# A change to a kernel

A Trainium2 kernel in raw Bass. Each change is traced through the code before it is run; then its result is given, and at the end why.

## The inputs

From the reference program:

~~~python
D_MODEL = 1024
BATCH = 1
SEQ = 4096
DEPTH = 1
CHUNK = 64
GLA_WIDTH = D_MODEL // 2
GLA_HEADS = 4
GLA_DV = GLA_WIDTH // GLA_HEADS
GLA_DK = GLA_DV // 2
GLA_KW = GLA_HEADS * GLA_DK
GLA_LOWRANK = 16
GLA_GATE_NORM = 16.0
HG_WIDTH = D_MODEL // 2
HG_EXPAND = 128
HG_HEADS = HG_WIDTH // HG_EXPAND
HG_DK = HG_EXPAND
HG_DV = HG_WIDTH // HG_HEADS
IN_WIDTHS = [GLA_KW, GLA_KW, GLA_WIDTH, GLA_WIDTH, GLA_LOWRANK,
             HG_WIDTH, HG_WIDTH, HG_WIDTH, HG_WIDTH, 2 * D_MODEL]
IN_TOTAL = int(sum(IN_WIDTHS))
IN_SPLITS = [int(s) for s in np.cumsum(IN_WIDTHS)[:-1]]
EPS = 1e-6
LB_FLOOR = 1e-30
kernel_name = "hybrid_gla_hgrn2_chunk_causal_adaln"
_drawn_inputs = setup_inputs
def setup_inputs(seed: int = 0) -> dict:
    key = jax.random.key(seed)
    ks = jax.random.split(key, 16)
    D = D_MODEL
    nrm = jax.random.normal
    f32 = jnp.float32
    return {
        "x": nrm(ks[0], (BATCH, SEQ, D), f32),
        "c": nrm(ks[1], (BATCH, D), f32),
        "norm_w": 1.0 + 0.02 * nrm(ks[2], (DEPTH, D), f32),
        "ada_w": nrm(ks[3], (DEPTH, D, 3 * D), f32) * D ** -0.5,
        "ada_b": 0.02 * nrm(ks[4], (DEPTH, 3 * D), f32),
        "w_in": nrm(ks[5], (DEPTH, D, IN_TOTAL), f32) * D ** -0.5,
        "gla_wa2": nrm(ks[6], (DEPTH, GLA_LOWRANK, GLA_KW), f32) * GLA_LOWRANK ** -0.5,
        "gla_ba": 0.1 * nrm(ks[7], (DEPTH, GLA_KW), f32),
        "gla_norm_w": 1.0 + 0.02 * nrm(ks[8], (DEPTH, GLA_DV), f32),
        "hgrn_gamma": nrm(ks[9], (DEPTH, HG_WIDTH), f32),
        "hgrn_norm_w": 1.0 + 0.02 * nrm(ks[10], (DEPTH, HG_DV), f32),
        "merge_b": 0.02 * nrm(ks[11], (DEPTH, 2 * D), f32),
        "w_up_gla": nrm(ks[12], (DEPTH, GLA_WIDTH, D), f32) * GLA_WIDTH ** -0.5,
        "w_up_hgrn": nrm(ks[13], (DEPTH, HG_WIDTH, D), f32) * HG_WIDTH ** -0.5,
        "w_out": nrm(ks[14], (DEPTH, D, D), f32) * D ** -0.5,
        "final_norm_w": 1.0 + 0.02 * nrm(ks[15], (D,), f32),
    }
def setup_inputs(seed=0):
    import zlib
    import numpy as np
    out = dict(_drawn_inputs(seed))
    spreads = {}
    factors = {'norm_w': 4.44,
     'gla_ba': 2.875,
     'gla_norm_w': 8.0,
     'hgrn_norm_w': 8.0,
     'merge_b': 8.0,
     'final_norm_w': 2.846}
    for name, (base, spread) in spreads.items():
        noise = np.random.default_rng([zlib.crc32(name.encode()), seed]).standard_normal(out[name].shape)
        drawn = base * np.exp(spread * noise) if base else spread * noise
        out[name] = __import__('jax').numpy.asarray(drawn.astype(out[name].dtype))
    for name, factor in factors.items():
        out[name] = (out[name] * factor).astype(out[name].dtype)
    return out
~~~

## The kernel

This version passes the check below. Parts that the changes do not touch are left out, as marked.

~~~python
import concourse.bass as bass
from concourse import mybir
from contextlib import ExitStack
P = 128
D = 1024
KT = D // P
T = 512
NT = T // P
CHUNK = 64
NC_BLK = T // CHUNK
LR = 16
GKW = 256
GW = GKW + LR
HEADS = 4
EPS = 1e-6
# ... lines 16 to 32 stand in the diff
            ("s", 0, 0, 0, False), ("s", 1, 0, 1, False), ("s", 0, 1, 0, False)]
B11, B21, T4, T1, T2, B22, T3 = 0, 2, 4, 6, 8, 10, 12
PIECES = 14
BANK_READ = {3: 2, 4: 4, 5: 8, 6: 10}
ADDS = {3: [(1, 0, 0, 0, 0), (1, 1, 1, 0, 0)],
# ... lines 38 to 41 left out
        11: [(1, 0, 0, 1, 9), (1, 1, 1, 1, 10)],
# ... lines 43 to 67 stand in the diff
    return SLOT_W if GK0 <= s < I0 else 1024
class Signal:
    def __init__(self, sem, per, head=0):
        self.sem, self.per, self.head = sem, per, head
    def at(self, b, n):
        return b * self.per + (self.head + n)
def build(nc, x, xt, mod_in, cols, rows, w_stream, ada, out):
# ... lines 75 to 79 left out
    with ctx:
        base = nc.sbuf_base
        top = [(base + 31) // 32 * 32]
        def sb(name, shape, dt, at=None):
            size = 4
            for n in shape[1:]:
                size *= n
            if at is None:
                at = top[0]
                top[0] = (at + size + 31) // 32 * 32
            return nc.alloc_sbuf_tensor_at(name, shape, dt, offset=at)
        def here():
            return top[0]
        def sem(name):
            return ctx.enter_context(nc.semaphore(name))
        def signal(name, per, head=0):
            return Signal(sem(name), per, head)
        h_at = here()
        h_hi = sb("h_hi", [P, KT, T], f32r)
        h_lo = sb("h_lo", [P, KT, T], f32r)
# ... lines 100 to 114 left out
        m_at = here()
# ... lines 116 to 123 left out
        ada_w = [sb(f"ada_w{n}", [P, KT, 512], fp32, at=at)
                 for n, at in enumerate((o_at, o_at + 16384, h_at + 16384, m_at + 16384))]
        mod_row = sb("mod_row", [P, 2 * D], fp32, at=m_at)
        q_at = here()
# ... lines 128 to 134 stand in the diff
        m_raw = sb("m_raw", [P, KT, T], fp32, at=oraw_at)
        w_b = sb("w_b", [P, 4, 1024], fp32, at=oraw_at)
        s_hi = sb("s_hi", [P, KT, T], f32r, at=o_at)
# ... lines 138 to 143 left out
        gates = sb("gates", [P, 2, 2, T], fp32)
# ... lines 145 to 148 left out
        h_tmp = sb("h_tmp", [P, KT, P], fp32)
# ... lines 150 to 163 left out
        cT, norm_w, merge_b, nw = col[:, 0:8], col[:, 8:16], col[:, 16:32], col[:, 32:34]
# ... lines 165 to 181 left out
        A = [bank(f"A{i}") for i in range(4)]
        F = [bank(f"F{i}") for i in range(2)]
        R = [bank(f"R{i}") for i in range(2)]
        F_BANK = F + A[2:4]
        OUT_BANK = [A[0:2], A[2:4], F]
        O_BANK = {4: F[0], 5: F[1], 6: F[1], 7: R[0]}
        Y_BANK = [F[0], F[1], R[0], R[1]]
        OT_BANK = A + R + A[0:2]
# ... lines 190 to 199 stand in the diff
        i_copied = signal("i_copied", 4)
# ... lines 201 to 204 left out
        hq_sig = signal("hq_sig", 4)
# ... lines 206 to 211 stand in the diff
        s_sum, s_hi_done = signal("s_sum", 3), signal("s_hi_done", 4)
# ... lines 213 to 219 stand in the diff
        log_a_ready, la_hi_done, la_split = (signal("log_a_ready", 1), signal("la_hi_done", 1),
# ... lines 221 to 241 left out
        x_sq = signal("x_sq", 4)
# ... lines 243 to 249 left out
        out_stored = signal("out_stored", 64, 64)
# ... lines 251 to 253 left out
        first_x_in = [sem(f"first_x_in{t}") for t in range(NT)]
        first_xf_in = [sem(f"first_xf_in{j}") for j in range(4)]
        ada_in = [[sem(f"ada_in{n}{half}") for half in "ab"] for n in range(6)]
# ... lines 257 to 261 left out
        def wait_tile(eng, b, group, t, s):
# ... lines 263 to 271 stand in the diff
        @block.sync
# ... lines 273 to 279 stand in the diff
                for i, part in ((0, w_hi), (1, w_lo)):
                    sp.dma_start(halves[s - RING, i, :, 0:n],
                                 part[:, s % RING, 0:n].bitcast(fp32)).then_inc(halves_kept[s % RING], 16)
# ... lines 283 to 290 stand in the diff
            def load_first_x(t):
                sp.dma_start(x_first[:, t, :], x[t * P:(t + 1) * P, :]).then_inc(first_x_in[t], 16)
            def load_pair(nb, j, first=False):
                sp.dma_start(pair(j, first), xt[bass.ds(nb * P, P), j * 2 * T:(j + 1) * 2 * T]
                             .rearrange("p (k n) -> p k n", k=2)).then_inc(
                                 first_xf_in[j] if first else xf_in[j % 2].sem, 16)
# ... lines 297 to 331 left out
            def body(b, last, first=False):
                for s in range(SLOTS):
                    if first and s == 0:
                        sp.wait_ge(ada_pe, 4)
                        sp.wait_ge(modT, 4)
                        load_ada(5)
                    if from_raw(b, s):
                        u = USE[b, s]
                        sp.wait_ge(w_split, u + 1)
                        if first and s in KEPT:
# ... lines 342 to 374 stand in the diff
                        store_out(b, -NT)
# ... lines 376 to 379 left out
            sp.wait_ge(out_stored.sem, out_stored.at(NB, 0))
        @block.gpsimd
        def _(pool):
            links = [0]
            def link(ins):
                links[0] += 1
                ins.then_inc(pool_link, 1)
                pool.wait_ge(pool_link, links[0])
# ... lines 388 to 414 left out
            def x_tile(nb, t):
                pool.wait_ge(x_sq.sem, x_sq.at(nb, t + 1))
                inverse_root(x_rs[:, t:t + 1], x_ss[:, t:t + 1], x_rstd)
            for t in range(NT):
                x_tile(0, t)
            head = pw[0]
# ... lines 421 to 434 stand in the diff
                    cols_ = slice(512 * (i % 2), 512 * (i % 2) + 512)
                    done(G(two, two, gate_bc[:, cols_].unsqueeze(1).broadcast_to([P, 2, 512]), ALU.mult))
# ... lines 437 to 445 stand in the diff
                    for i, piece in ((0, B11), (2, B21), (3, B22)):
# ... lines 447 to 453 stand in the diff
                    store(1, T3 + q)
                    done(G(w_b[:, 3, :], w_b[:, 3, :], w_b[:, 0, :], ALU.subtract))
# ... lines 456 to 461 stand in the diff
                early, late = slice(0, T // 2), slice(T // 2, T)
                a, c = m_raw[:, 2 * jp, :], m_raw[:, 2 * jp + 1, :]
                pool.wait_ge(m_split.sem, m_split.at(b, 2 * jp + 2))
                G(c[:, late], a[:, late], c[:, late], ALU.add).then_inc(m_link.sem, 1)
                pool.wait_ge(m_link.sem, m_link.at(b, 3 * jp + 1))
                G(a[:, late], a[:, early], a[:, late], ALU.subtract).then_inc(m_link.sem, 1)
                pool.wait_ge(m_link.sem, m_link.at(b, 3 * jp + 2))
                G(a[:, early], c[:, late], a[:, early], ALU.subtract).then_inc(m_link.sem, 1)
                pool.wait_ge(m_link.sem, m_link.at(b, 3 * jp + 3))
                G(c[:, early], c[:, early], a[:, early], ALU.subtract).then_inc(s_sum.sem, 1)
            def body(b, last, first=False):
                nonlocal pow_base
                pw[0] = 0
# ... lines 475 to 487 stand in the diff
                for t in range(NT):
# ... lines 489 to 493 left out
        def _(act):
            AF = nc.scalar.activation
            link_at = [None, 0, 0]
            def link(ins):
                link_at[1] += 1
                ins.then_inc(act_link, 1)
                act.wait_ge(act_link, link_at[0] * ACT_LINKS + (link_at[2] + link_at[1])
                            if link_at[0] is not None else link_at[1])
            def split_hi(b, s):
# ... lines 503 to 520 stand in the diff
                act.wait_ge(x_scaled.sem, x_scaled.at(nb, j + 1))
                for kk in range(2):
# ... lines 523 to 526 left out
            AF(c_act[:, :], cT, ACT.Sigmoid).then_inc(act_pre, 1)
# ... lines 528 to 547 left out
            def softplus_abs(buf, signals):
                link(AF(buf, buf, ACT.Abs))
                link(AF(buf, buf, ACT.Exp, scale=-1.0))
                AF(buf, buf, ACT.Ln, bias=1.0).then_inc(signals.sem, 1)
            flat = lambda t: t[:, :, :].rearrange("p t n -> p (t n)")
            def y_square(b, t):
                act.wait_ge(y_add.sem, y_add.at(b, ROWS_DONE[t]))
# ... lines 555 to 560 stand in the diff
                else:
                    act.wait_ge(last_sum.sem, last_sum.at(b, 1))
                two = slice(2 * jp, 2 * jp + 2)
                AF(s_hi[:, two, :].rearrange("p k n -> p (k n)"), m_raw[:, two, :].rearrange("p k n -> p (k n)"),
                   ACT.Copy).then_inc(s_hi_done.sem, 1)
            def body(b, last):
                link_at[0], link_at[1] = b, 0
                for s in range(SLOTS):
# ... lines 569 to 581 left out
                    if s == GV0 + 3:
                        for t in range(NT):
                            wait_tile(act, b, 3, t, s)
                            AF(v_g[:, t, :], A[t][:, :], ACT.Copy).then_inc(gv_copied.sem, 1)
                    for fam, at in ((0, GZ0 + 3), (1, HZ0 + 3)):
                        if s == at:
                            if fam:
                                act.wait_ge(og_ready.sem, og_ready.at(b, 4))
                            for t in range(NT):
                                if fam == 0:
# ... lines 592 to 598 stand in the diff
                    if HQ0 <= s < GZ0:
                        n = s - HQ0
# ... lines 601 to 618 stand in the diff
                            s_high(b, jp)
                    if s == OUT0 + 12:
# ... lines 621 to 671 left out
                    for i in range(8):
                        if s == STEP_AT[i] + 1:
# ... lines 674 to 680 stand in the diff
                                for r in range(2):
                                    last_copy = AF(heads[:, :, r, :], F[r][:, 0:GKW].rearrange("p (q n) -> p q n", q=2),
                                                   ACT.Copy)
                                last_copy.then_inc(o_copied.sem, 1)
                            else:
                                AF(o_tm[:, t, 512:1024], O_BANK[i][:, :], ACT.Copy).then_inc(o_copied.sem, 1)
# ... lines 687 to 692 left out
                    for i in range(8):
                        if s == OT_AT[i]:
                            fam, t = divmod(i, 4)
                            act.wait_ge(oT_done.sem, oT_done.at(b, i + 1))
                            src = OT_BANK[i]
                            AF(o_hi[:, 4 * fam:4 * fam + 4, t * P:(t + 1) * P],
                               src[:, :].rearrange("p (a n) -> p a n", a=4), ACT.Copy,
# ... lines 700 to 707 stand in the diff
                            if s == H_HIGH_AT[j]:
# ... lines 709 to 716 left out
        def _(dve):
            V = nc.vector
            link_at = [None, 0, 0]
            def link(ins):
                link_at[1] += 1
                ins.then_inc(dve_link, 1)
                dve.wait_ge(dve_link, link_at[0] * DVE_LINKS + (link_at[2] + link_at[1])
                            if link_at[0] is not None else link_at[1])
# ... lines 725 to 832 left out
            def bank_adds(b, i):
                if i in (3, 6):
                    dve.wait_ge(xy_in[i // 6].sem, xy_in[i // 6].at(b, 32))
                for pair_, tt, t, half, behind in ADDS[i]:
                    if behind:
# ... lines 838 to 843 stand in the diff
                link_at[0], link_at[1] = b, 0
                for s in range(SLOTS):
                    if s in (GZ0 + 3, HZ0 + 3):
                        fam = (s - GZ0) // 4
                        for t in range(NT):
# ... lines 849 to 855 stand in the diff
                        V.scalar_tensor_tensor(out=q_h[:, n, :], in0=F[n % 2][:, :], scalar=float(P) ** -0.5,
                                               in1=gates[:, 0, n % 2, :], op0=ALU.mult,
                                               op1=ALU.mult).then_inc(hq_used.sem, 1)
                    if s in UP_SLOT:
                        j = UP_SLOT[s]
                        dve.wait_ge(mg_used.sem, mg_used.at(b, 2 * j + 2))
# ... lines 862 to 866 left out
                        V.tensor_tensor(m_raw[:, j, :], gates[:, j % 2, 0, :], gates[:, j % 2, 1, :],
                                        ALU.add).then_inc(up_used.sem, 1)
                    if s == SLOTS - 1:
                        bank_adds(b, s - OUT0)
                    to = (b, s + RING) if s + RING < SLOTS else (b + 1, s + RING - SLOTS)
                    if to in USE:
                        split_lo(*to)
                    if first and s in (1, 3):
# ... lines 875 to 884 stand in the diff
                        one_, two_ = m_raw[:, 6, :], m_raw[:, 7, :]
                        for n, (to, x0, x1, op) in enumerate((
# ... lines 887 to 889 left out
                            V.tensor_tensor(to, x0, x1, op).then_inc(sum_link.sem, 1)
# ... lines 891 to 995 left out
                    for i in range(8):
                        if s == OT_AT[i]:
# ... lines 998 to 1000 left out
                            V.scalar_tensor_tensor(
                                out=o_lo[:, 4 * fam:4 * fam + 4, frames],
                                in0=OT_BANK[i][:, :].rearrange("p (a n) -> p a n", a=4),
# ... lines 1004 to 1009 stand in the diff
                        for j in range(4):
                            if s == X_SCALE_AT[j]:
# ... lines 1012 to 1025 left out
        def _(pe):
# ... lines 1027 to 1061 left out
            h_, w_, o_, m_, s_ = (h_hi, h_lo), (w_hi, w_lo), (o_hi, o_lo), (m_hi, m_lo), (s_hi, s_lo)
            def token_major(b, s, part, parts, k_per, width, src, free, free_n=(1, 2, 3, 4), banks=A):
                if s < GK0:
                    pe.wait_ge(h_split.sem, h_split.at(b, s + 1))
                for t in range(NT):
# ... lines 1067 to 1071 left out
                    for kk in range(k_per):
                        k = part * k_per + kk
                        for n, (ia, iw) in enumerate(PASSES):
                            last = mm(banks[t][:, 0:width], src[ia][:, k, t * P:(t + 1) * P],
# ... lines 1076 to 1082 stand in the diff
                for k in range(KT):
# ... lines 1084 to 1095 stand in the diff
                    pe.wait_ge(halves_in[s % RING], 32 * (kept_nth(b, s) + 1))
# ... lines 1097 to 1109 left out
                elif s < GZ0:
# ... lines 1111 to 1115 left out
                    feature_major(b, s, F[n % 2])
                elif s < HZ0:
# ... lines 1118 to 1123 stand in the diff
                        pe.wait_ge(o_copied.sem, o_copied.at(b, (5, 7)[g]))
                    else:
                        pe.wait_ge(mg_used.sem, mg_used.at(b, 2 * j + g - 1))
                    feature_major(b, s, F[g])
                elif s in UP_SLOT:
                    j = UP_SLOT[s]
                    if j == 0:
# ... lines 1131 to 1136 stand in the diff
                                kk = 4 * g + k
# ... lines 1138 to 1144 stand in the diff
                    if q == 0 and n < 2:
                        pe.wait_ge(up_used.sem, up_used.at(b, 7 + n))
                    if n < 2:
                        pe.wait_ge(m_split.sem, m_split.at(b, 4 * q + 3 + n))
                    if n == 2 and q == 0:
                        pe.wait_ge(mg_used.sem, mg_used.at(b, 16))
# ... lines 1151 to 1154 left out
                    src = m_ if kind == "m" else s_
                    for tt in range(2):
                        at = half * (T // 2) + tt * P
                        for kk in range(2):
                            for n_, (ia, iw) in enumerate(PASSES):
                                last = mm(OUT_BANK[pair_][tt][:, :], src[ia][:, 2 * (2 * q + kk) + f, at:at + P],
# ... lines 1161 to 1167 stand in the diff
                    pe.wait_ge(a_ready.sem, a_ready.at(b, 1))
# ... lines 1169 to 1284 left out
    at, part = 0, {}
    for name, width in (("gq", 256), ("gk", 256), ("gv", 512), ("gz", 512), ("lr", 16), ("hq", 512),
                        ("hf", 512), ("hi", 512), ("hz", 512), ("mg", 2048)):
        part[name] = w[:, at:at + width]
# ... lines 1289 to 1333 left out
~~~

## The check

Each version is built for the chip and then run in the instruction-level simulator with its race detector on. The run must end, and the outputs must be finite and agree with the reference within bounds. A version can fail by a data race, a semaphore race, a deadlock, NaN or inf, wrong values, a read of memory that it has not written, or a refusal by the build. The simulator fills memory that was never written with NaN and refuses most reads of bytes that still belong to an earlier tile. The race detector takes semaphore waits and drains, with what follows from them, as order. Queue order serves between TensorE's matmuls and transposes, except in the row-tile case below; on another engine it does not order a compute instruction's write after an earlier compute instruction's read, whatever the distance. It also counts as data races, when nothing orders them, two engines on one PSUM bank and 32-partition quadrant, reads included; two matmuls from different row tiles of one tiling mode into one bank and quadrant; and two Pool instructions in which different Q7 cores both read or both write the same 16 partitions, the cores being counted from each operand's start partition. A wait on an engine's compute instruction covers its earlier compute instructions. Most reads of SBUF or PSUM bytes last written under another tensor's name are refused, padding included.

## Change 1, to the kernel above

~~~diff
--- before.py
+++ after.py
@@ -16,17 +16,16 @@
 RAW, RING = 4, 3
 SLOT_W = 4 * GW
 F0, GK0, I0, GV0, GQ0, HQ0, GZ0, HZ0, MG0 = 0, 4, 6, 10, 14, 16, 20, 24, 28
-MG_SLOT, UP_SLOT, _s = {}, {}, MG0
-for _j in range(KT):
-    for _g in range(2):
-        MG_SLOT[_s] = (_j, _g)
-        _s += 1
-    if _j >= 1:
-        UP_SLOT[_s] = _j - 1
-        _s += 1
-UP_SLOT[_s] = KT - 1
-_s += 1
-OUT0 = _s
+PAIR_AT = [28, 34, 43, 52]
+UP_SLOT = {32: 0, 33: 1, 41: 2, 42: 3, 50: 4, 51: 5, 59: 6, 60: 7}
+MG_SLOT = {28: (0, 0), 29: (0, 1), 30: (1, 0), 31: (1, 1)}
+SEVEN = {}
+for _p in range(1, 4):
+    for _i, _at in enumerate((0, 2, 3, 5)):
+        MG_SLOT[PAIR_AT[_p] + _at] = (2 * _p + _i // 2, _i % 2)
+    for _n in range(7):
+        SEVEN[PAIR_AT[_p] + _n] = (_p, _n)
+OUT0 = 61
 SLOTS = OUT0 + 14
 FEAT = [0, 4, 1, 5, 2, 6, 3, 7]
 PRODUCTS = [("m", 0, 0, 0, True), ("m", 1, 0, 1, True), ("m", 1, 1, 2, True), ("s", 1, 1, 1, True),
@@ -43,25 +42,40 @@
         13: [(0, 0, 2, 0, 5), (0, 0, 2, 1, 7), (0, 1, 3, 0, 6), (0, 1, 3, 1, 8)]}
 ROWS_DONE = (11, 12, 14, 16)
 UP_AT = {j: s for s, j in UP_SLOT.items()}
+UP_SPLIT = {s: (5, 6) if j == 6 else (j,) for s, j in UP_SLOT.items() if j != 5}
 MG_AT = {v: s for s, v in MG_SLOT.items()}
 STEP_AT = [GZ0 + i for i in range(8)]
 OG_AT = [24, 24, 25, 26, 28, 28, 29, 29]
 OT_AT = [28, 28, 28, 28, 29, 29, 30, 30]
-XSQ_AT = [40, 40, 43, 44]
-XR_AT = 48
-X_SCALE_AT = [49, 60, 65, 65]
-H_HIGH_AT = [49, 61, 65, 65]
-H_LOW_AT = [50, 62, 65, 65]
-assert SLOTS == 66 and SLOTS % RING == 0
+XSQ_AT = [43, 43, 48, 50]
+XR_AT = 55
+X_SCALE_AT = [58, 69, 74, 74]
+H_HIGH_AT = [58, 70, 74, 74]
+H_LOW_AT = [59, 71, 74, 74]
+assert SLOTS % RING == 0
 BLOCKS = 8
 KEPT = range(RING, OUT0)
+T_OF = {2: 0, 3: 1, 4: 2, 6: 3}
+def seven(b, s):
+    return b > 0 and s in SEVEN
+def empty(b, s):
+    return b == 0 and s in SEVEN and s not in MG_SLOT
 def from_raw(b, s):
-    return b == 0 or s not in KEPT
+    if b == 0:
+        return not empty(b, s)
+    return s not in KEPT or (s in SEVEN and SEVEN[s][1] in T_OF)
 USES = [(b, s) for b in range(BLOCKS) for s in range(SLOTS) if from_raw(b, s)]
 USE = {v: u for u, v in enumerate(USES)}
+DONE, _n = {}, 0
+for _b in range(BLOCKS):
+    for _s in range(SLOTS):
+        _n += not empty(_b, _s)
+        DONE[_b, _s] = _n
+def stored_on(s):
+    return len([n for n in KEPT if n < s and n % RING == s % RING and not empty(0, n)])
 def kept_nth(b, s):
-    per = len([n for n in KEPT if n % RING == s % RING])
-    return (b - 1) * per + (s - RING) // RING
+    ring = [n for n in KEPT if n % RING == s % RING and not from_raw(1, n)]
+    return (b - 1) * len(ring) + ring.index(s)
 ADA_DVE = [5, 5, 6, 6, 8, 8]
 ACT_LINKS, DVE_LINKS = 14, 19
 def slot_width(s):
@@ -128,7 +142,19 @@
         q_h = sb("q_h", [P, HEADS, T], fp32)
         xn = sb("xn", [P, 2, D], fp32, at=q_at)
         xf = sb("xf", [P, 2, 2, T], fp32, at=q_at)
+        qg_at = here()
         q_g = sb("q_g", [P, 2, T], fp32)
+        m_units = [sb(name, [P, 2 * KT, T], dt, at=m_at) for name, dt in (("m_units", fp32), ("m_unitsr", f32r))]
+        def m_unit(dt_, j):
+            return m_units[dt_][:, j:2 * KT:KT, :].rearrange("p a (c n) -> p a c n", c=2)
+        S1, S2, S4, S3 = range(4)
+        S_raw, S_lo = ([sb(f"S1_{n}", [P, 2, 2, 256], dt, at=q_at)[:, :, :, :], sb(f"S2_{n}", [P, 2, 2, 256], dt, at=qg_at)[:, :, :, :],
+                        m_unit(i, 5), sb(f"S3_{n}", [P, 2, 2, 256], dt, at=q_at + 4096)[:, :, :, :]]
+                       for i, (n, dt) in enumerate((("raw", fp32), ("lo", f32r))))
+        def h_quarter(part, f, late):
+            return part[:, 4 * f:4 * f + 4, 256 * late:256 * late + 256].rearrange("p (a c) n -> p a c n", c=2)
+        S_hi = [m_unit(1, 6), m_unit(1, 7), h_quarter(h_hi, 0, 1), h_quarter(h_lo, 0, 1)]
+        m_b = [sb(f"m_b{i}", [P, 2, 512], fp32, at=m_at + at) for i, at in enumerate((8192, 12288, 24576, 28672))]
         oraw_at = here()
         o_tm = sb("o_tm", [P, NT, 2 * 512], fp32)
         x_first = sb("x_first", [P, NT, D], fp32, at=oraw_at)
@@ -190,10 +216,10 @@
         raw_in = [sem(f"raw_in{r}") for r in range(RAW)]
         halves_in = [sem(f"halves_in{r}") for r in range(RING)]
         halves_kept = [sem(f"halves_kept{r}") for r in range(RING)]
-        halves = nc.dram_tensor("halves", [len(KEPT), 2, P, SLOT_W], fp32, kind="Internal").ap()
+        halves = nc.dram_tensor("halves", [OUT0 - RING, 2, P, SLOT_W], fp32, kind="Internal").ap()
         pieces = nc.dram_tensor("pieces", [PIECES, P, 1024], fp32, kind="Internal").ap()
         w_hi_done, w_split = sem("w_hi_done"), sem("w_split")
-        slot_done = signal("slot_done", SLOTS)
+        slot_done = sem("slot_done")
         a_done = signal("a_done", 18)
         f_copied = signal("f_copied", 4)
         gk_copied = signal("gk_copied", 4)
@@ -206,6 +232,12 @@
         hq_used = signal("hq_used", 4)
         mg_used = signal("mg_used", 16, 16)
         up_used = signal("up_used", 8)
+        m_cp, m_add = signal("m_cp", 12, -12), signal("m_add", 12, -12)
+        hs, hs_hi, hs_lo = signal("hs", 8, -8), signal("hs_hi", 4, -4), signal("hs_lo", 4, -4)
+        m_b_in = [sem(f"m_b_in{i}") for i in range(4)]
+        m_b_out = [sem(f"m_b_out{i}") for i in range(4)]
+        m_b_link = sem("m_b_link")
+        m_pieces = nc.dram_tensor("m_pieces", [12, P, 1024], fp32, kind="Internal").ap()
         m_hi_done = signal("m_hi_done", 8)
         m_split = signal("m_split", 8)
         y_add = signal("y_add", 16, 16)
@@ -213,7 +245,8 @@
         s_lo_done = signal("s_lo_done", 4)
         sum_link, last_sum = signal("sum_link", 3), signal("last_sum", 1)
         b_in = [sem(f"b_in{i}") for i in range(4)]
-        pieces_link, pieces_out = sem("pieces_link"), sem("pieces_out")
+        pieces_link = sem("pieces_link")
+        pieces_out = [sem(f"pieces_out{i}") for i in range(4)]
         lrT_done, lrT_copied = signal("lrT_done", 1), signal("lrT_copied", 1)
         y_done, y_added = signal("y_done", 1), signal("y_added", 1)
         g_act = signal("g_act", 1)
@@ -263,9 +296,14 @@
             if t < 3:
                 eng.wait_ge(a_done.sem, a_done.at(b, 3 * group + t + 1))
             else:
-                eng.wait_ge(slot_done.sem, slot_done.at(b, s + 1))
+                eng.wait_ge(slot_done, DONE[b, s])
         def pair(j, first):
             return gates[:, j - 2, :, :] if first and j >= 2 else xf[:, j % 2, :, :]
+        def pieces_kept(eng):
+            for i in range(4):
+                eng.wait_ge(pieces_out[i], 16 * (2 if i == 1 else 4))
+        def mg_banks(p, g):
+            return (F[0], F[1]) if g == 0 else (A[2], A[3]) if p == 3 else (R[0], R[1])
         def xy(t):
             return xy_[t // 2][:, t % 2, :]
         block = ctx.enter_context(nc.Block())
@@ -273,7 +311,14 @@
         def _(sp):
             def load_w(u):
                 s, r = USES[u][1], u % RAW
-                src = pieces[s - OUT0, :, :] if s >= OUT0 else w_stream[s, :, 0:slot_width(s)]
+                b = USES[u][0]
+                if s >= OUT0:
+                    src = pieces[s - OUT0, :, :]
+                elif seven(b, s):
+                    p, n = SEVEN[s]
+                    src = m_pieces[4 * (p - 1) + T_OF[n], :, :]
+                else:
+                    src = w_stream[s, :, 0:slot_width(s)]
                 sp.dma_start(w_raw[:, r, 0:slot_width(s)], src).then_inc(raw_in[r], 16)
             def keep_halves(s):
                 n = slot_width(s)
@@ -283,8 +328,16 @@
             def load_halves(s):
                 n = slot_width(s)
                 for i, part in ((0, w_hi), (1, w_lo)):
-                    sp.dma_start(part[:, s % RING, 0:n].bitcast(fp32),
-                                 halves[s - RING, i, :, 0:n]).then_inc(halves_in[s % RING], 16)
+                    if s in SEVEN:
+                        p, product = SEVEN[s]
+                        at = PAIR_AT[p] + (3 if product == 5 else 0) - RING
+                        f = 0 if product == 0 else 1
+                        sp.dma_start(part[:, s % RING, 0:1024].bitcast(fp32).rearrange("p (g n) -> p g n", g=2),
+                                     halves[at:at + 3:2, i, :, 512 * f:512 * f + 512]
+                                     .rearrange("g p n -> p g n")).then_inc(halves_in[s % RING], 16)
+                    else:
+                        sp.dma_start(part[:, s % RING, 0:n].bitcast(fp32),
+                                     halves[s - RING, i, :, 0:n]).then_inc(halves_in[s % RING], 16)
             def load_x(nb, t):
                 sp.dma_start(xn[:, t % 2, :],
                              x[bass.ds(nb * T + t * P, P), :]).then_inc(xn_in[t % 2].sem, 16)
@@ -342,33 +395,46 @@
                             keep_halves(s)
                         if u + RAW < len(USES):
                             if USES[u + RAW] == (0, OUT0):
-                                sp.wait_ge(pieces_out, PIECES * 16)
+                                pieces_kept(sp)
+                            if USES[u + RAW] == (1, PAIR_AT[1] + 2):
+                                for i in range(4):
+                                    sp.wait_ge(m_b_out[i], 48)
                             load_w(u + RAW)
-                    if not first and s + RING in KEPT:
+                    if not first and s + RING in KEPT and not from_raw(b, s + RING):
                         if (b, s) == (1, 0):
                             for r in range(RING):
-                                sp.wait_ge(halves_kept[r], 32 * len([n for n in KEPT if n % RING == r]))
-                        sp.wait_ge(slot_done.sem, slot_done.at(b, s + 1))
+                                sp.wait_ge(halves_kept[r], 32 * stored_on(OUT0 + (r - OUT0) % RING))
+                        sp.wait_ge(slot_done, DONE[b, s])
                         load_halves(s + RING)
-                    early = 0 if first else 3
-                    if s + early in (37, 38) and not last:
-                        load_x(b + 1, s + early - 37)
-                    if s + early == 43 and not last:
-                        for t in (2, 3):
-                            sp.wait_ge(x_sq.sem, x_sq.at(b + 1, t - 1))
-                            load_x(b + 1, t)
-                    if s + early in (50, 51) and not last:
-                        sp.wait_ge(x_sq.sem, x_sq.at(b + 1, s + early - 47))
-                        load_pair(b + 1, s + early - 50)
-                    if s in (54, 65) and not last:
-                        n = 1 if s == 54 else 2
+                    if first:
+                        if s in (39, 41):
+                            load_x(1, s // 41)
+                        if s == 48:
+                            for t in (2, 3):
+                                sp.wait_ge(x_sq.sem, x_sq.at(1, t - 1))
+                                load_x(1, t)
+                        if s in (59, 60):
+                            sp.wait_ge(x_sq.sem, x_sq.at(1, s - 56))
+                            load_pair(1, s - 59)
+                    elif not last:
+                        if s == 5:
+                            sp.wait_ge(out_stored.sem, out_stored.at(b, 0))
+                            for t in range(NT):
+                                sp.dma_start(x_first[:, t, :], x[bass.ds((b + 1) * T + t * P, P), :]).then_inc(
+                                    first_x_in[t], 16)
+                        if s in (55, 58):
+                            sp.wait_ge(x_sq.sem, x_sq.at(b + 1, 4))
+                            sp.wait_ge(slot_done, DONE[b, s])
+                            load_pair(b + 1, s // 58)
+                    if s in (63, 74) and not last:
+                        n = 1 if s == 63 else 2
                         sp.wait_ge(h_split.sem, h_split.at(b + 1, n))
                         load_pair(b + 1, n + 1)
-                    if s in (54, 56):
-                        if s == 54:
+                    if s in (63, 65):
+                        if s == 63:
                             sp.wait_ge(up_used.sem, up_used.at(b, 8))
-                        for t in (0, 1) if s == 54 else (2, 3):
-                            if s == 56:
+                        for t in (0, 1) if s == 63 else (2, 3):
+                            if s == 65:
                                 sp.wait_ge(s_lo_done.sem, s_lo_done.at(b, t - 1))
                             sp.dma_start(xy(t), x[bass.ds(b * T + t * P, P), :]).then_inc(xy_in[t // 2].sem, 16)
                     if s == 2 and not first:
@@ -421,14 +487,14 @@
             PER = 8 + 2 * NT
             def out_pieces():
                 G = nc.gpsimd.tensor_tensor
-                steps, stored = [0], [0]
+                steps, stored = [0], [0] * 4
                 def done(ins):
                     steps[0] += 1
                     ins.then_inc(pieces_link, 1)
                     pool.wait_ge(pieces_link, steps[0])
                 def store(i, piece):
-                    stored[0] += 1
-                    pool.dma_start(pieces[piece, :, :], w_b[:, i, :]).then_inc(pieces_out, 16)
+                    stored[i] += 1
+                    pool.dma_start(pieces[piece, :, :], w_b[:, i, :]).then_inc(pieces_out[i], 16)
                 def gated(i, q):
                     pool.wait_ge(b_in[i], 16 * (q + 1))
                     two = w_b[:, i, :].rearrange("p (k n) -> p k n", k=2)
@@ -437,9 +503,9 @@
                 for q in range(2):
                     if q == 0:
                         pool.wait_ge(ada_pe, 5)
-                    else:
-                        pool.wait_ge(pieces_out, 16 * stored[0])
                     for i, part in ((0, 0), (2, 2), (3, 6), (1, 4)):
+                        if q:
+                            pool.wait_ge(pieces_out[i], 16 * stored[i])
                         pool.dma_start(w_b[:, i, :], w_stream[OUT0 + part + q, :, 0:1024]).then_inc(b_in[i], 16)
                     if q == 0:
                         pool.wait_ge(mg_used.sem, 16)
@@ -447,7 +513,8 @@
                         gated(i, q)
                         store(i, piece + q)
                     gated(1, q)
-                    pool.wait_ge(pieces_out, 16 * stored[0])
+                    for i in (0, 2, 3):
+                        pool.wait_ge(pieces_out[i], 16 * stored[i])
                     done(G(w_b[:, 0, :], w_b[:, 1, :], w_b[:, 0, :], ALU.subtract))
                     store(0, T1 + q)
                     done(G(w_b[:, 1, :], w_b[:, 3, :], w_b[:, 1, :], ALU.subtract))
@@ -456,6 +523,25 @@
                     store(3, T2 + q)
                     done(G(w_b[:, 2, :], w_b[:, 2, :], w_b[:, 3, :], ALU.subtract))
                     store(2, T4 + q)
+            def merge_pieces():
+                G = nc.gpsimd.tensor_tensor
+                pool.wait_ge(slot_done, DONE[0, 28])
+                for p in range(1, 4):
+                    for i, (to, f) in enumerate(((0, 0), (3, 0), (0, 1), (3, 1))):
+                        if p > 1:
+                            pool.wait_ge(m_b_out[i], 16 * (p - 1))
+                        at = PAIR_AT[p] + to
+                        pool.dma_start(m_b[i][:, :, :], w_stream[at:at + 3:2, :, 512 * f:512 * f + 512]
+                                       .rearrange("g p n -> p g n")).then_inc(m_b_in[i], 16)
+                    for n, (to, x0, x1, piece) in enumerate(((0, 1, 0, 1), (1, 3, 1, 3), (3, 3, 0, 2), (2, 2, 3, 0))):
+                        for i in (0, 1) if n == 0 else (3,) if n == 1 else (2,) if n == 3 else ():
+                            pool.wait_ge(m_b_in[i], 16 * p)
+                        if n:
+                            pool.wait_ge(m_b_link, 4 * (p - 1) + n)
+                        G(m_b[to][:, :, :], m_b[x0][:, :, :], m_b[x1][:, :, :], ALU.subtract).then_inc(m_b_link, 1)
+                        pool.wait_ge(m_b_link, 4 * (p - 1) + n + 1)
+                        pool.dma_start(m_pieces[4 * (p - 1) + piece, :, :].rearrange("p (g n) -> p g n", g=2),
+                                       m_b[to][:, :, :]).then_inc(m_b_out[to], 16)
             m_link = signal("m_link", 9)
             def m_sums(b, jp):
                 G = nc.gpsimd.tensor_tensor
@@ -475,13 +561,18 @@
                 pow_base = lambda n: b * PER + (head + n)
                 if first:
                     out_pieces()
+                elif not last:
+                    for t in range(NT):
+                        x_tile(b + 1, t)
                 for i in range(8):
                     fam, t = divmod(i, 4)
                     pool.wait_ge(ssq_done.sem, ssq_done.at(b, i + 1))
                     inverse_root(rstd[:, fam, 4 * t:4 * t + 4], ssq[:, fam, 4 * t:4 * t + 4], rstd_ready)
+                if first:
+                    merge_pieces()
                 m_sums(b, 0)
                 m_sums(b, 1)
-                if not last:
+                if first:
                     for t in range(NT):
                         x_tile(b + 1, t)
                 m_sums(b, 2)
@@ -503,18 +594,18 @@
                 u = USE[b, s]
                 r = u % RAW
                 act.wait_ge(raw_in[r], 16 * (u // RAW + 1))
-                if b == 0 and s - RING in KEPT:
-                    act.wait_ge(halves_kept[s % RING], 32 * (s // RING - 1))
+                if b == 0 and stored_on(s):
+                    act.wait_ge(halves_kept[s % RING], 32 * stored_on(s))
                 n = slot_width(s)
                 AF(w_hi[:, s % RING, 0:n], w_raw[:, r, 0:n], ACT.Copy).then_inc(w_hi_done, 1)
             def x_square(nb, t, first=False):
-                if first:
-                    act.wait_ge(first_x_in[t], 16)
+                if nb != 1:
+                    act.wait_ge(first_x_in[t], 16 * max(nb, 1))
                 else:
                     act.wait_ge(xn_in[t % 2].sem, xn_in[t % 2].at(nb, (t // 2 + 1) * 16))
                 if t:
                     act.wait_ge(x_sq.sem, x_sq.at(nb, t))
-                link(AF(h_tmp[:, :, :].rearrange("p a n -> p (a n)"), x_first[:, t, :] if first else xn[:, t % 2, :],
+                link(AF(h_tmp[:, :, :].rearrange("p a n -> p (a n)"), xn[:, t % 2, :] if nb == 1 else x_first[:, t, :],
                         ACT.Square, scale=D ** -0.5, accum_out=x_ss[:, t:t + 1]))
                 nc.scalar.activation(small[:, 0:1], x_ss[:, t:t + 1], ACT.Copy).then_inc(x_sq.sem, 1)
             def h_high(nb, j, first=False):
@@ -555,6 +646,24 @@
                 link(AF(h_tmp[:, :, :].rearrange("p a n -> p (a n)"), xy(t), ACT.Square, scale=D ** -0.5,
                         accum_out=y_ss[:, t:t + 1]))
                 nc.scalar.activation(small[:, 1:2], y_ss[:, t:t + 1], ACT.Copy).then_inc(y_sq.sem, 1)
+            def merge_out(b, p, n):
+                halves_ = slice(0, 256), slice(256, 512)
+                ja, jb, c0 = 0, 1, 4 * (p - 1)
+                if n == 1:
+                    act.wait_ge(up_used.sem, up_used.at(b, 2 * p))
+                for at, (j, late, y, half) in {1: (ja, 0, 1, 0), 2: (ja, 1, 1, 1), 3: (jb, 1, 1, 0),
+                                               4: (jb, 0, 0, 0)}.items():
+                    if n == at:
+                        for g in range(2):
+                            last = AF(gates[:, j, g, halves_[late]], mg_banks(p, g)[y][:, halves_[half]], ACT.Copy)
+                        last.then_inc(m_cp.sem, 1)
+                if n == 6:
+                    for j in range(2):
+                        act.wait_ge(m_add.sem, m_add.at(b, c0 + 3 + j))
+                        for g in range(2):
+                            feat = g * KT + FEAT[2 * p + j]
+                            AF(gates[:, j, g, :], gates[:, j, g, :], ACT.Sigmoid,
+                               bias=merge_b[:, feat:feat + 1]).then_inc(mg_used.sem, 1)
             def s_high(b, jp):
                 if jp < 3:
                     act.wait_ge(s_sum.sem, s_sum.at(b, jp + 1))
@@ -592,7 +701,7 @@
                                     act.wait_ge(dS_done.sem, dS_done.at(b, t + 1))
                                 wait_tile(act, b, 4 + fam, t, s)
                                 AF(v_g[:, t, :], A[t][:, :], ACT.Sigmoid).then_inc(z_sig.sem, 1)
-                    act.wait_ge(slot_done.sem, slot_done.at(b, s + 1))
+                    act.wait_ge(slot_done, DONE[b, s])
                     if GQ0 <= s < HQ0:
                         n = s - GQ0
                         AF(q_g[:, n, :], F[n % 2][:, :], ACT.Copy, scale=0.125).then_inc(gq_used.sem, 1)
@@ -601,18 +710,26 @@
                         if n >= 2:
                             act.wait_ge(hq_used.sem, hq_used.at(b, n - 1))
                         AF(gates[:, 0, n % 2, :], F[n % 2][:, :], ACT.Sigmoid).then_inc(hq_sig.sem, 1)
-                    if s in MG_SLOT:
+                    if s in MG_SLOT and not seven(b, s):
                         j, g = MG_SLOT[s]
                         if j >= 2 and g == 0:
-                            act.wait_ge(m_split.sem, m_split.at(b, j - 1))
+                            act.wait_ge(up_used.sem, up_used.at(b, j - 1))
                         AF(gates[:, j % 2, g, :], F[g][:, :], ACT.Sigmoid,
                            bias=merge_b[:, g * KT + FEAT[j]:g * KT + FEAT[j] + 1]).then_inc(mg_used.sem, 1)
                     to = (b, s + RING) if s + RING < SLOTS else (b + 1, s + RING - SLOTS)
                     if to in USE:
                         split_hi(*to)
-                    if s in UP_SLOT:
-                        j = UP_SLOT[s]
+                    if seven(b, s):
+                        merge_out(b, *SEVEN[s])
+                    for i, at in ((S1, 33), (S2, 34), (S4, 35), (S3, 35)):
+                        if b and s == at:
+                            act.wait_ge(hs.sem, hs.at(b, {S1: 5, S2: 7, S4: 8, S3: 6}[i]))
+                            AF(S_hi[i], S_raw[i], ACT.Copy).then_inc(hs_hi.sem, 1)
+                    for j in UP_SPLIT.get(s, ()):
                         act.wait_ge(up_used.sem, up_used.at(b, j + 1))
+                        if b == 0 and j == 4:
+                            for i in range(4):
+                                act.wait_ge(m_b_out[i], 48)
                         AF(m_hi[:, j, :], m_raw[:, j, :], ACT.Copy).then_inc(m_hi_done.sem, 1)
                     for jp, at in ((0, OUT0 - 1), (1, OUT0 - 1), (2, OUT0), (3, OUT0 + 1)):
                         if s == at:
@@ -674,7 +791,9 @@
                             fam, t = divmod(i, 4)
                             if i == 0:
                                 act.wait_ge(out_stored.sem, out_stored.at(b, 0))
-                                act.wait_ge(pieces_out, PIECES * 16)
+                            if b == 0 and i < 4:
+                                act.wait_ge(pieces_out[i], 16 * (2 if i == 1 else 4))
+                                act.wait_ge(pieces_link, 16 if i == 3 else 15)
                             act.wait_ge(o_done.sem, o_done.at(b, i + 1))
                             if fam == 0:
                                 heads = o_tm[:, t, 0:512].rearrange("p (q r n) -> p q r n", q=2, r=2)
@@ -700,8 +819,8 @@
                                scale=nw[:, fam:fam + 1]).then_inc(o_hi_done.sem, 1)
                     if not last:
                         for t in range(NT):
-                            if s == XSQ_AT[t]:
-                                if t == 0:
+                            if s == (8 + t if b else XSQ_AT[t]):
+                                if t == 0 and b == 0:
                                     act.wait_ge(ssq_done.sem, ssq_done.at(b, 8))
                                 x_square(b + 1, t)
                         for j in range(4):
@@ -838,6 +957,30 @@
                         dve.wait_ge(y_add.sem, y_add.at(b, behind))
                     tile = xy(t)[:, half * 512:half * 512 + 512]
                     V.tensor_tensor(tile, tile, OUT_BANK[pair_][tt][:, :], ALU.add).then_inc(y_add.sem, 1)
+            def merge_adds(b, p, n):
+                c0 = 4 * (p - 1)
+                for at, after, j, late, y in ((1, 1, 0, 0, 0), (5, 4, 1, 0, 1), (6, 4, 0, 1, 0), (6, 4, 1, 1, 0)):
+                    if n == at:
+                        dve.wait_ge(m_cp.sem, m_cp.at(b, c0 + after))
+                        for g in range(2):
+                            part = gates[:, j, g, 256 * late:256 * late + 256]
+                            last = V.tensor_tensor(part, part, mg_banks(p, g)[y][:, 0:256], ALU.add)
+                        last.then_inc(m_add.sem, 1)
+            def h_sums(b, s):
+                TT = V.tensor_tensor
+                if s in (30, 31):
+                    for i, f, late in ((S2, 0, 0), (S3, 0, 1)) if s == 30 else ((S1, 1, 1), (S4, 1, 0)):
+                        TT(S_raw[i], h_quarter(h_hi, f, late).bitcast(fp32), h_quarter(h_lo, f, late).bitcast(fp32),
+                           ALU.add).then_inc(hs.sem, 1)
+                for at, n, to, x0, x1, op in ((32, 4, S1, S1, S3, ALU.add), (32, 5, S3, S2, S3, ALU.subtract),
+                                              (33, 6, S2, S1, S2, ALU.subtract), (33, 7, S4, S4, S2, ALU.subtract)):
+                    if s == at:
+                        dve.wait_ge(hs.sem, hs.at(b, n))
+                        TT(S_raw[to], S_raw[x0], S_raw[x1], op).then_inc(hs.sem, 1)
+                for n, (i, at) in enumerate(((S1, 34), (S2, 35), (S4, 36), (S3, 36))):
+                    if s == at:
+                        dve.wait_ge(hs_hi.sem, hs_hi.at(b, n + 1))
+                        TT(S_lo[i], S_raw[i], S_hi[i].bitcast(fp32), ALU.subtract).then_inc(hs_lo.sem, 1)
             def over_tiles(row, n):
                 return row.unsqueeze(1).broadcast_to([P, NT, n])
             def body(b, last, first=False):
@@ -849,7 +992,7 @@
                             dve.wait_ge(z_sig.sem, z_sig.at(b, 4 * fam + t + 1))
                             V.tensor_tensor(v_g[:, t, :], A[t][:, :], v_g[:, t, :],
                                             ALU.mult).then_inc(z_used.sem, 1)
-                    dve.wait_ge(slot_done.sem, slot_done.at(b, s + 1))
+                    dve.wait_ge(slot_done, DONE[b, s])
                     if HQ0 <= s < GZ0:
                         n = s - HQ0
                         dve.wait_ge(hq_sig.sem, hq_sig.at(b, n + 1))
@@ -875,10 +1018,12 @@
                         gate_partial(s // 2)
                     if first and s in (5, 7):
                         gate_column(s // 7)
-                    if s in UP_SLOT:
+                    for j in UP_SPLIT.get(s, ()):
                         dve.wait_ge(m_hi_done.sem, m_hi_done.at(b, j + 1))
                         V.tensor_tensor(m_lo[:, j, :], m_raw[:, j, :], m_hi[:, j, :].bitcast(fp32),
                                         ALU.subtract).then_inc(m_split.sem, 1)
+                    if seven(b, s):
+                        merge_adds(b, *SEVEN[s])
                     if s == OUT0 - 1:
                         dve.wait_ge(m_split.sem, m_split.at(b, 8))
                         early, late = slice(0, T // 2), slice(T // 2, T)
@@ -1004,6 +1149,8 @@
                                 scalar=nw[:, fam:fam + 1],
                                 in1=o_hi[:, 4 * fam:4 * fam + 4, frames].bitcast(fp32),
                                 op0=ALU.mult, op1=ALU.subtract).then_inc(o_split.sem, 1)
+                    if b:
+                        h_sums(b, s)
                     if not last:
                         if s == XR_AT - 1:
                             root_diagonals(b + 1)
@@ -1076,7 +1223,7 @@
                                       w_[iw][:, s % RING, kk * width:(kk + 1) * width],
                                       start=(k == 0 and n == 0), stop=(k == KT - 1 and n == 2))
                     if t == NT - 1:
-                        last.then_inc(slot_done.sem, 1)
+                        last.then_inc(slot_done, 1)
                     elif part == parts - 1:
                         last.then_inc(a_done.sem, 1)
             def feature_major(b, s, dst):
@@ -1084,12 +1231,43 @@
                     for n, (iw, ia) in enumerate(PASSES):
                         last = mm(dst[:, :], w_[iw][:, s % RING, k * P:(k + 1) * P], h_[ia][:, k, :],
                                   start=(k == 0 and n == 0), stop=(k == KT - 1 and n == 2))
-                last.then_inc(slot_done.sem, 1)
+                last.then_inc(slot_done, 1)
+            def merge_seven(b, s, p, n):
+                c0 = 4 * (p - 1)
+                if n == 0:
+                    if p == 1:
+                        pe.wait_ge(mg_used.sem, mg_used.at(b, 4))
+                    else:
+                        pe.wait_ge(m_add.sem, m_add.at(b, c0))
+                    if p == 3:
+                        pe.wait_ge(up_used.sem, up_used.at(b, 6))
+                if n == 4:
+                    pe.wait_ge(m_add.sem, m_add.at(b, c0 + 1))
+                if n in (3, 5, 6):
+                    pe.wait_ge(m_cp.sem, m_cp.at(b, c0 + {3: 2, 5: 3, 6: 4}[n]))
+                of_h = {0: (0, 0), 1: (1, 0), 2: (1, 1)}
+                of_s = {3: S1, 4: S2, 5: S4, 6: S3}
+                if n in of_s:
+                    pe.wait_ge(hs_lo.sem, hs_lo.at(b, of_s[n] + 1))
+                    src = S_hi[of_s[n]], S_lo[of_s[n]]
+                else:
+                    src = h_quarter(h_hi, *of_h[n]), h_quarter(h_lo, *of_h[n])
+                for g in range(2):
+                    at = 256 if n == 2 else 0
+                    dst = mg_banks(p, g)[0 if n in (0, 4, 6) else 1][:, at:at + 256]
+                    for kk in range(4):
+                        for i, (iw, ia) in enumerate(PASSES):
+                            last = mm(dst, w_[iw][:, s % RING, 512 * g + kk * P:512 * g + (kk + 1) * P],
+                                      src[ia][:, kk // 2, kk % 2, :], start=(n < 4 and kk == 0 and i == 0),
+                                      stop=(kk == 3 and i == 2), skip_group_check=True)
+                last.then_inc(slot_done, 1)
             def slot(b, s):
                 if s == 19:
                     pe.wait_ge(a_h_in.sem, a_h_in.at(b, 64))
                     pe.wait_ge(a_g_in.sem, a_g_in.at(b, 64))
                     pe.wait_ge(kexp_g.sem, kexp_g.at(b, 2))
+                if empty(b, s):
+                    return
                 if from_raw(b, s):
                     pe.wait_ge(w_split, USE[b, s] + 1)
                 else:
@@ -1118,6 +1296,8 @@
                     token_major(b, s, s - GZ0, 4, 2, 512, h_, gv_copied)
                 elif s < MG0:
                     token_major(b, s, s - HZ0, 4, 2, 512, h_, z_used)
+                elif seven(b, s):
+                    merge_seven(b, s, *SEVEN[s])
                 elif s in MG_SLOT:
                     j, g = MG_SLOT[s]
                     if j == 0:
@@ -1131,6 +1311,8 @@
                         pe.wait_ge(o_split.sem, o_split.at(b, 8))
                     elif j >= 2:
                         pe.wait_ge(up_used.sem, up_used.at(b, j - 1))
+                    if b and j == 7:
+                        pe.wait_ge(m_add.sem, m_add.at(b, 12))
                     for g in range(2):
                         for k in range(HEADS):
                             for n, (iw, ia) in enumerate(PASSES):
@@ -1138,7 +1320,7 @@
                                 last = mm(A[2 * (j % 2) + g][:, :], w_[iw][:, s % RING, kk * P:(kk + 1) * P],
                                           o_[ia][:, kk, :], start=(k == 0 and n == 0),
                                           stop=(k == HEADS - 1 and n == 2))
-                    last.then_inc(slot_done.sem, 1)
+                    last.then_inc(slot_done, 1)
                 else:
                     n, q = divmod(s - OUT0, 2)
                     kind, f, half, pair_, fresh = PRODUCTS[n]
@@ -1161,7 +1343,7 @@
                                           w_[iw][:, s % RING, kk * 512:(kk + 1) * 512],
                                           start=(fresh and q == 0 and kk == 0 and n_ == 0),
                                           stop=(q == 1 and kk == 1 and n_ == 2), skip_group_check=True)
-                    last.then_inc(slot_done.sem, 1)
+                    last.then_inc(slot_done, 1)
             def increments(b, i):
                 fam, t = divmod(i, 4)
                 if i == 0:
~~~

### Trace

1. Hunks, in order.
   - Slot tables: `PAIR_AT`, `SEVEN`, `UP_SLOT`; OUT0 goes to 61, SLOTS to 75. New `T_OF`, `seven`, `empty`, `DONE`, `stored_on`; `kept_nth` changes.
   - Buffers: `m_units`, `S_raw`, `S_lo`, `S_hi` and `m_b` over m, q and h bytes.
   - Semaphores: `slot_done` becomes plain; `m_cp`, `m_add`, `hs`, `hs_hi`, `hs_lo`, `m_b_*` are new; `pieces_out` is split in four. `mg_banks` is new.
   - SP: `load_w`, `load_halves` and the x and xf loads move.
   - Pool: `out_pieces` waits per buffer; `merge_pieces` is new; `x_tile` moves.
   - ACT: `split_hi` wait, `x_square`, `merge_out`, MG wait, S highs, `UP_SPLIT`, o_tm guards.
   - DVE: `merge_adds`, `h_sums`, `UP_SPLIT`.
   - PE: `merge_seven`, `empty`, an extra wait for up slot j=7.

2. Slots. PAIR_AT 34, 43 and 52 give seven slots each: 34-40, 43-49, 52-58. The up slots are 32, 33, 41, 42, 50, 51, 59, 60. OUT0 = 61, 61 + 14 = 75, and 75 % 3 = 0. In block 0 the empty slots are 35, 38, 40, 44, 47, 49, 53, 56, 58. `DONE` does not rise on them and PE returns without an increment, so waits there ask for a value already due.

3. Is the algebra right? Call the h blocks B11=(f0, early), B12=(f0, late), B21=(f1, early), B22=(f1, late).
   - `h_sums` loads S2=B11, S3=B12, S1=B22, S4=B21. It then forms S1=B22+B12, S3=B11-B12, S2=S1-B11, S4=B21-S2.
   - `merge_pieces` forms T1=Wb0-Wa0, T3=Wb1-Wb0, T2=Wb1-T1 and Wa1-T2=-T4, in pieces 1, 3, 2 and 0, matching T_OF.
   - Products: n0 P1, n1 P2, n2 -P4, n3 P5, n4 P6, n5 P3, n6 P7.
   - a early = P2+P1. a late = -P4+(P1+P6+P7). b late = P5+(P1+P6+P7). b early = (P1+P6)+(P5+P3). These are the Winograd sums, so values are right if ordered.

4. Accumulation bits. Bank index 0 takes n0 with start, then n4 and n6 without: they add. Bank index 1 takes n1, n2 and n3 with start, then n5 without. The n3 start clears the bits of the whole bank, but the Trainium skill's PSUM page says `first_mm` clears bits, not data. n5 covers columns 0:256, whose bits n3 set, so it adds.

5. Names. `S_lo` of S1 to S3 is written and read under its own f32r name. S4 low is written and read through `m_unitsr`, as are the highs of S1 and S2. The highs of S4 and S3 use h_hi and h_lo themselves. No read crosses names in the printed lines.

6. Are the reused bytes free?
   - S4 sits in m units 5, and the highs of S1 and S2 in units 6 and 7. The splits of j=5 and 6 come at slot 59, behind `act.wait_ge(slot_done, DONE[b, s])`; the last reads are n=3, 4, 5 at slots 55, 56, 57. Free.
   - xf pair 0 covers S1 and is loaded at slot 55 after `DONE[b, 55]`, where n=3 ends. Pair 1 covers S3 and waits at 58, where n=6 ends. Both close.
   - The last tenants of q bytes before slot 30 are in left-out lines, so nothing is concluded there.

7. `merge_pieces` loads. For p=2, buffer i waits for `m_b_out[i]` at 16, so its store has read it; Pool also waited on every subtraction through `m_b_link`. Totals reach 48, and SP asks 48 on all four before loading use (1, 36). Ordered.

8. PE against the readers of the merge banks, p=1, b=1, g=0: index 0 is F[0], index 1 is F[1].
   - n=0 (slot 34) writes F[0]; n=1 (slot 35) writes F[1] columns 0:256.
   - ACT in slot 35 waits for `slot_done`, then runs entry `1: (ja, 0, 1, 0)`. It reads F[1][:, 0:256] into gates and raises `m_cp` to c0+1.
   - DVE in slot 35 waits for that value and reads F[0].
   - n=2 (slot 36) writes `at = 256`, bank index 1: F[1][:, 256:512], all partitions.

9. Does anything hold n=2 until ACT's slot 35 read has ended? In `merge_seven`, the n == 0 waits have passed and the n == 4 wait comes later. `if n in (3, 5, 6)` excludes 2, and h quarters take no `hs_lo` wait. The remaining printed wait is `pe.wait_ge(w_split, USE[b, s] + 1)`, as slot 36 is from_raw. That split is issued by `split_hi`/`split_lo` with to = s + RING, in slot 33. It therefore covers ACT only up to slot 33, before the slot 35 read.

10. Could a later link serve? `m_cp` c0+1 is awaited by DVE only. PE first waits on `m_cp` at n=3, value c0+2, which comes after n=2. ACT's wait at n=1 was on PE's slot 35 increment, which orders the read after n=1 but not before n=2. Nothing printed orders the pair.

11. Do disjoint columns save it? The PSUM page says different addresses in one bank and quadrant still collide between TensorE and ScalarE, and the check counts exactly that. The g=1 banks R[1], and A[3] for p=3, meet the same pair. Blocks 1 to 7 each repeat it three times.

12. The other pairs. n=3 waits `m_cp` c0+2, so both bank 1 copies have ended. n=4 waits `m_add` c0+1, so DVE's F[0] read has ended. n=5 waits c0+3 and n=6 waits c0+4. DVE at n=5 reads bank index 1 while PE writes index 0. The next pair's n=0 waits `m_add` at 4(p-1), all four adds. Only n=2 has no such guard.

13. Hang check. ACT's slot 35 wait on `up_used` 2p=2 is met by DVE in slot 33. `m_add` for the sigmoids comes from DVE at n=6 after `m_cp` c0+4, which ACT raised at n=4. No cycle appears. Waits in PE's left-out body lines are not guessed at.

14. Weighing. Arithmetic, names and buffer reuse close. The n=2 matmuls of each pair write the bank that ACT is reading for n=1, with no printed wait between them. It is first met in block 1, slots 35 and 36, on every schedule as an unordered pair. The forecast is a data race reported on a PSUM bank.

Verdict before the run: it fails with a data race (chance of passing: 7 in 100).

### Result

The version failed with a data race.

~~~text
PsumBankConflict: PSUM bank conflict (core 0): Activation READ(F1) and the earlier PE WRITE(F1) both use PSUM bank 5, partitions 0-31, and nothing orders them: the earlier instruction is PE instruction #2796 and engine Activation is only synchronized with PE instructions through #2784.
Prior Instruction I-14134 :  PE Matmult out=[dt.float32@F1_set+256:[[512, 128], [1, 256]]] in=[dt.float32r@h_hi_49_set+3840:[[4096, 128], [1, 256]], dt.float32r@w_lo_53_set+384:[[3264, 128], [1, 128]]] start_tensor_calc=False stop_tensor_calc=True tile_size=(128, 128) tile_position=(0, 0) 
Current Instruction I-3769 : ACT Activation wait:S[up_used]>=10 out=[dt.float32@gates_105_set:[[2048, 128], [1, 256]]] in=[dt.float32@F1_set:[[512, 128], [1, 256]], 0, 1, 0] func=ActivationFunctionType.Copy 
~~~

## Trying a fix

Step 9 found this fault. The message's PE write to `F1_set+256` is n=2, g=0; the Activation read, waiting `up_used` at 10 = 8 + 2, is block 1's p=1, n=1 copy. PE needs `m_cp` c0+1 before n=2, which covers every pair's g=0 and g=1 banks.

~~~diff
--- before.py
+++ after.py
@@ -1244,6 +1244,6 @@
                 if n == 4:
                     pe.wait_ge(m_add.sem, m_add.at(b, c0 + 1))
-                if n in (3, 5, 6):
-                    pe.wait_ge(m_cp.sem, m_cp.at(b, c0 + {3: 2, 5: 3, 6: 4}[n]))
+                if n in (2, 3, 5, 6):
+                    pe.wait_ge(m_cp.sem, m_cp.at(b, c0 + {2: 1, 3: 2, 5: 3, 6: 4}[n]))
                 of_h = {0: (0, 0), 1: (1, 0), 2: (1, 1)}
                 of_s = {3: S1, 4: S2, 5: S4, 6: S3}
~~~

The increment to c0+1 sits on the second copy of n=1, and a wait on it covers the first, so both banks are free before n=2 writes. ACT's copy needs only slot 35's `slot_done` and `up_used` 2, both due before n=2, so no cycle is seen. The remaining printed bank pairs already have waits. What remains is a fault in left-out lines or later slots that this stop hid; a pass is likelier. Chance of passing: 82 in 100.

The patched version passed the check.

The pass shows that the check finds no second fault behind the first; the patched version was not run on a chip. The patch cures the fault, and no part of the change is undone. It gives up the overlap of n=2's matmuls with ACT's n=1 copies. The forecast's "ACT's copy needs only slot 35's `slot_done` and `up_used` 2" is false: `split_hi(*to)`, with its `raw_in` wait, also precedes it in ACT's slot 35.

## Why change 1 failed

The deciding rule is on the Trainium skill's PSUM page and in the check: two engines on one bank and quadrant conflict even at disjoint columns.

Before the change, PE waited `mg_used.at(b, 2 * j + g - 1)`, or for j=0 on `o_copied`, before `feature_major(b, s, F[g])`, so ACT's last read of that bank had ended.

A chip would be harmed when the two overlap: the page gives `PSUM_COLLISION`, status 1004 and mostly wrong read data (this kernel on a chip: not run).

The trace in hindsight. The forecast of a data race was right. Steps 8 to 11 decided it and hold against the message. Recounted: nine empty slots, 4 adds per pair, `up_used` 2 met in slot 33, the split for slot 36 issued in slot 33. The same pair on R[1] and A[3], which step 11 names, and in later blocks was not reached by the failing run; the patched version ran through them with the wait in place. Steps 6 and 13 left open what unseen lines decide. The pass of the patched version supports the closings on algebra and buffer reuse in the simulator.

To carry over. When two products are packed into separate columns of one PSUM bank, check that a wait orders the second matmul and another engine's read of the first product, one way or the other. Disjoint columns do not separate two engines' accesses in one bank and quadrant.
